# A change to a kernel

A Trainium2 kernel in Tile. Each change is traced through the code before it is run; then its result is given, and at the end why.

## The inputs

From the reference program:

~~~python
D_MODEL = 1024
BATCH = 1
SEQ = 512
DEPTH = 2
N_META = 16
CHUNK = 128
PAD_FRONT = (-N_META) % CHUNK
RET_HEADS = 4
RET_QK_DIM = D_MODEL // 8
RET_V_DIM = 2 * RET_QK_DIM
RET_QK_W = RET_HEADS * RET_QK_DIM
RET_V_W = RET_HEADS * RET_V_DIM
CONV_CH = D_MODEL
CONV_WIDTH = 31
MIX_IN_EVEN = 2 * RET_QK_W + 2 * RET_V_W + 2 * CONV_CH
MIX_OUT_EVEN = RET_V_W + CONV_CH
RET_DECAY_OFFSET = 5.0
ROPE_BASE = 10000.0
SB_HEADS = 16
SB_HEAD_DIM = D_MODEL // SB_HEADS
D_FF = 4 * D_MODEL
EPS = 1e-6
N_EVEN = (DEPTH + 1) // 2
N_ODD = DEPTH // 2
kernel_name = "hybrid_retention_conformer_stickbreaking_trunk"
_first_inputs = setup_inputs
_drawn_inputs = setup_inputs
def setup_inputs(seed: int = 0) -> dict:
    key = jax.random.key(seed)
    ks = jax.random.split(key, 17)
    nrm = lambda kk, shape, s: jax.random.normal(kk, shape, jnp.float32) * s
    return {
        "x": nrm(ks[0], (BATCH, SEQ, D_MODEL), 1.0),
        "meta": nrm(ks[1], (N_META, D_MODEL), 1.0),
        "norm_mix_g": 1.0 + nrm(ks[2], (DEPTH, D_MODEL), 0.02),
        "norm_mlp_g": 1.0 + nrm(ks[3], (DEPTH, D_MODEL), 0.02),
        "even_w_in": nrm(ks[4], (N_EVEN, D_MODEL, MIX_IN_EVEN), D_MODEL ** -0.5),
        "even_ret_gn_g": 1.0 + nrm(ks[5], (N_EVEN, RET_HEADS, RET_V_DIM), 0.02),
        "even_conv_w": nrm(ks[6], (N_EVEN, CONV_WIDTH, CONV_CH), CONV_WIDTH ** -0.5),
        "even_conv_b": nrm(ks[7], (N_EVEN, CONV_CH), 0.01),
        "even_conv_ln_g": 1.0 + nrm(ks[8], (N_EVEN, CONV_CH), 0.02),
        "even_conv_ln_b": nrm(ks[9], (N_EVEN, CONV_CH), 0.01),
        "even_w_out": nrm(ks[10], (N_EVEN, MIX_OUT_EVEN, D_MODEL), MIX_OUT_EVEN ** -0.5),
        "odd_w_qkv": nrm(ks[11], (N_ODD, D_MODEL, 3 * D_MODEL), D_MODEL ** -0.5),
        "odd_q_norm_g": 1.0 + nrm(ks[12], (N_ODD, SB_HEAD_DIM), 0.02),
        "odd_k_norm_g": 1.0 + nrm(ks[13], (N_ODD, SB_HEAD_DIM), 0.02),
        "odd_w_o": nrm(ks[14], (N_ODD, D_MODEL, D_MODEL), D_MODEL ** -0.5),
        "mlp_w1": nrm(ks[15], (DEPTH, D_MODEL, D_FF), D_MODEL ** -0.5),
        "mlp_w2": nrm(ks[16], (DEPTH, D_FF, D_MODEL), D_FF ** -0.5),
    }
def setup_inputs(seed=0):
    import zlib
    import numpy as np
    out = dict(_first_inputs(seed))
    spreads = {}
    factors = {'norm_mlp_g': 2.674,
     'even_ret_gn_g': 6.556,
     'even_conv_b': 6.871,
     'even_conv_ln_g': 5.792,
     'even_conv_ln_b': 8.0,
     'odd_q_norm_g': 8.0,
     'odd_k_norm_g': 8.0}
    for name, (base, spread) in spreads.items():
        noise = np.random.default_rng([zlib.crc32(name.encode()), seed]).standard_normal(out[name].shape)
        drawn = base * np.exp(spread * noise) if base else spread * noise
        out[name] = __import__('jax').numpy.asarray(drawn.astype(out[name].dtype))
    for name, factor in factors.items():
        out[name] = (out[name] * factor).astype(out[name].dtype)
    return out
def setup_inputs(seed=0):
    import zlib
    import numpy as np
    out = dict(_drawn_inputs(seed))
    spreads = {}
    factors = {'even_ret_gn_g': 32.522,
     'even_conv_ln_g': 33.714,
     'even_conv_ln_b': 47.635,
     'odd_q_norm_g': 200.0,
     'odd_k_norm_g': 200.0,
     'norm_mlp_g': 2.932,
     'odd_w_qkv': 4.457,
     'odd_w_o': 4.507}
    for name, (base, spread) in spreads.items():
        noise = np.random.default_rng([zlib.crc32(name.encode()), seed]).standard_normal(out[name].shape)
        drawn = base * np.exp(spread * noise) if base else spread * noise
        out[name] = __import__('jax').numpy.asarray(drawn.astype(out[name].dtype))
    for name, factor in factors.items():
        out[name] = (out[name] * factor).astype(out[name].dtype)
    return out
~~~

## The kernel

This version passes the check below.

~~~python
import math
from contextlib import ExitStack
import numpy as np
import concourse.bass as bass
import concourse.tile as tile
from concourse import mybir
from concourse._compat import with_exitstack
F32 = mybir.dt.float32
F32R = mybir.dt.float32r
BF16 = mybir.dt.bfloat16
AF = mybir.ActivationFunctionType
ALU = mybir.AluOpType
PSUM = bass.MemoryType.PSUM
P = 128
SEQ = 512
NMETA = 16
T = SEQ + NMETA
HT = T // 2
D = 1024
NK = D // P
DFF = 4 * D
TAPS = 31
EPS = 1e-6
RH = 4
SBH = 16
PC_NORM = 0
PC_QN = PC_NORM + 4 * NK
PC_KN = PC_QN + 1
PC_CONVW = PC_KN + 1
PC_CONVB = PC_CONVW + NK * TAPS
PC_LNG = PC_CONVB + NK
PC_LNB = PC_LNG + NK
PC_GN = PC_LNB + NK
NPC = PC_GN + NK
CC_ID = 0
CC_ONE = CC_ID + P
CC_BLK = CC_ONE + P
CC_CAUS = CC_BLK + P
CC_COS = CC_CAUS + P
CC_SIN = CC_COS + T
CC_MASK = CC_SIN + T
CC_KDEC = CC_MASK + RH * P
CC_S = CC_KDEC + RH
CC_S2 = CC_S + RH
NCC = CC_S2 + RH
RET_LOGG = [math.log1p(-(2.0 ** (-5.0 - h))) for h in range(RH)]
RET_GC = [math.exp(P * lg) for lg in RET_LOGG]
DBG = None
KA = 6
def unit_order():
    units = []
    for j in range(NK):
        units += [("w_in", 0, 4096 + j * P), ("w_in", 0, 3072 + j * P)]
    for h in range(RH):
        units += [("w_in", 0, 512 + h * P), ("w_in", 0, h * P)]
        units += [("w_in", 0, 1024 + h * 256 + e * P) for e in range(2)]
        units += [("w_in", 0, 2048 + h * 256 + e * P) for e in range(2)]
    for part in range(2):
        units += [("w_out", part * D, m * P) for m in range(NK)]
    units += mlp_units(0)
    for p in range(8):
        units += [("w_qkv", 0, 2 * D + p * P), ("w_qkv", 0, D + p * P), ("w_qkv", 0, p * P)]
    units += [("w_oa", 0, m * P) for m in range(NK)]
    units += [("w_ob", KA * P, m * P) for m in range(0, NK, NK // (NK - KA))]
    units += mlp_units(1)
    return units
MLP_STEPS = [(1, 0), (1, 1), (2, 0), (1, 2), (2, 1), (1, 3), (2, 2), (2, 3)]
def mlp_units(layer):
    units = []
    for which, c in MLP_STEPS:
        for m in range(NK):
            if which == 1:
                units.append((f"w1_{layer}", 0, c * D + m * P))
            else:
                units.append((f"w2_{layer}", c * D, m * P))
    return units
@with_exitstack
def trunk(ctx, tc, xT, wts, par, con, out):
    nc = tc.nc
    pool = lambda name, **kw: ctx.enter_context(tc.tile_pool(name=name, **kw))
    cp = pool("const", bufs=1)
    wp = pool("wts", bufs=2)
    sp = pool("small", bufs=2)
    act = pool("act", bufs=1)
    def psums():
        st = ExitStack()
        return (st, st.enter_context(tc.tile_pool(name="pmm", bufs=2, space=PSUM)),
                st.enter_context(tc.tile_pool(name="pax", bufs=3, space=PSUM)),
                st.enter_context(tc.tile_pool(name="pst", bufs=1, space=PSUM)))
    psum, pmm, pax, pst = psums()
    ca = cp.tile([P, CC_COS], F32, name="ca")
    nc.scalar.dma_start(ca, con[:, :CC_COS])
    pt = cp.tile([P, PC_CONVW], F32, name="pt")
    nc.scalar.dma_start(pt, par[:, :PC_CONVW])
    ident = ca[:, CC_ID:CC_ID + P]
    ones = ca[:, CC_ONE:CC_ONE + P]
    col = lambda c: pt[:, c:c + 1]
    mcol = lambda c: ptm[:, c - PC_CONVW:c - PC_CONVW + 1]
    h = [act.tile([P, T], F32, name=f"h{m}") for m in range(NK)]
    for m in range(NK):
        nc.sync.dma_start(h[m], xT[m])
    state = {"unit": 0}
    order = unit_order()
    WB = 3
    def weights(what):
        u = state["unit"]
        assert order[u][0] == what, (order[u], what)
        state["unit"] = u + 1
        raw = wp.tile([P, NK, P], F32, tag="raw", name=f"raw{u}", bufs=3)
        nc.sync.dma_start(raw, wts[u])
        hi = wp.tile([P, NK, P], F32R, tag="whi", name=f"whi{u}", bufs=2)
        lo = wp.tile([P, NK, P], F32R, tag="wlo", name=f"wlo{u}", bufs=2)
        nc.scalar.copy(hi, raw)
        eng = nc.gpsimd if what == "w_in" else nc.vector
        eng.tensor_tensor(lo, raw, hi.bitcast(F32), ALU.subtract)
        return hi, lo
    def two(ap):
        return ap.rearrange("p (a b) -> p a b", a=2)
    def gemm(what, x, n, ks=range(NK)):
        hi, lo = weights(what)
        ps = pmm.tile([P, 2, 512], F32, tag="mm", name=f"mm{state['unit']}")
        halves = [(0, HT), (1, HT)] if n == T else [(0, SEQ)]
        w = HT if n == T else SEQ
        last = len(ks) - 1
        for i, k in enumerate(ks):
            xh, xl = x[k]
            for t, (a, b) in enumerate(((hi, xh), (hi, xl), (lo, xh))):
                for hf, _ in halves:
                    nc.tensor.matmul(
                        ps[:, hf, :w], a[:, k, :], b[:, hf * w:hf * w + w],
                        start=(i == 0 and t == 0), stop=(i == last and t == 2),
                    )
        return ps[:, :, :HT] if n == T else ps[:, 0, :SEQ]
    def v2(ap, n):
        return two(ap) if n == T else ap
    def new_set(pl, tag, name):
        return [
            (pl.tile([P, T], F32R, tag=f"{tag}h{k}", name=f"{name}h{k}"),
             pl.tile([P, T], F32R, tag=f"{tag}l{k}", name=f"{name}l{k}"))
            for k in range(NK)
        ]
    def split(dst, src, n):
        nc.scalar.copy(dst[0][:, :n], src)
        nc.vector.tensor_tensor(dst[1][:, :n], src, dst[0][:, :n].bitcast(F32), ALU.subtract)
    def split_g(dst, src, g, n):
        nc.scalar.activation(dst[0][:, :n], src, AF.Copy, scale=g)
        nc.vector.scalar_tensor_tensor(
            dst[1][:, :n], src, g, dst[0][:, :n].bitcast(F32), ALU.mult, ALU.subtract)
    class Sum:
        def __init__(self, name, n):
            self.acc, self.name, self.n, self.i = None, name, n, 0
        def add(self, src):
            if self.acc is None:
                self.acc = src
                return
            new = sp.tile([P, T], F32, tag="sum", name=f"{self.name}s{self.i}")
            self.i += 1
            nc.gpsimd.tensor_tensor(new[:, :self.n], self.acc, src, ALU.add)
            self.acc = new[:, :self.n]
        def total(self, dst, scale, bias=0.0):
            w = HT if self.n == T else SEQ
            for hf in range(self.n // w):
                sl = slice(hf * w, hf * w + w)
                ps = pst.tile([P, 512], F32, tag="st", name=f"{self.name}ps{hf}")[:, :w]
                nc.tensor.matmul(ps, ones, self.acc[:, sl], start=True, stop=True)
                nc.vector.tensor_scalar(dst[:, sl], ps, scale, bias, ALU.mult, ALU.add)
    def square(src, n, name):
        sq = sp.tile([P, T], F32, tag="sq", name=name)
        nc.scalar.square(sq[:, :n], src) if hasattr(nc.scalar, "square") else nc.scalar.activation(sq[:, :n], src, AF.Square)
        return sq[:, :n]
    def rsqrt(dst, xv, shape, name, pl=None, tag="rs"):
        full = [P, shape[1]] if shape[1] < SEQ else [P, T]
        y0 = dst
        t = (pl or sp).tile(full, F32, tag=f"{tag}t", name=f"{name}t", bufs=1)[:, :shape[1]]
        nc.scalar.activation(y0, xv, AF.Abs_reciprocal_sqrt)
        nc.scalar.activation(t, y0, AF.Square)
        nc.vector.scalar_tensor_tensor(t, t, -0.5, xv, ALU.mult, ALU.mult)
        nc.vector.scalar_tensor_tensor(dst, t, 1.5, y0, ALU.add, ALU.mult)
    def rstd(sums, name, scaled=False, pl=None):
        n = sums.n
        xv = sp.tile([P, T], F32, tag="xv", name=f"{name}xv", bufs=1)
        sums.total(xv, 1.0 / D, EPS)
        rb = (pl or sp).tile([P, T], F32, tag="rb", name=f"{name}rb", bufs=1)
        rsqrt(rb[:, :n], xv[:, :n], [P, n], name)
        if scaled:
            nc.vector.tensor_scalar(xv[:, :n], xv[:, :n], EPS, None, ALU.mult)
            return rb, xv
        return rb
    poolA = ExitStack()
    actA = poolA.enter_context(tc.tile_pool(name="actA", bufs=1))
    mix = ExitStack()
    mp = mix.enter_context(tc.tile_pool(name="mix", bufs=1))
    mp2 = mix.enter_context(tc.tile_pool(name="mix2", bufs=2))
    ctm = mp.tile([P, NCC - CC_COS], F32, name="ctm")
    nc.scalar.dma_start(ctm, con[:, CC_COS:])
    ptm = mp.tile([P, NPC - PC_CONVW], F32, name="ptm")
    nc.scalar.dma_start(ptm, par[:, PC_CONVW:])
    ct = lambda c, n=1: ctm[:, c - CC_COS:c - CC_COS + n]
    setA = new_set(actA, "A", "xn")
    s = Sum("n0", T)
    for m in range(NK):
        split_g(setA[m], h[m], col(PC_NORM + m), T)
        s.add(square(h[m], T, f"n0q{m}"))
    rb0 = rstd(s, "n0")
    HW = T + TAPS - 1
    hdn = [mp.tile([P, HW], F32, name=f"hdn{j}") for j in range(NK)]
    def conv(j):
        acc = [mp2.tile([P, T], F32, tag=f"acc{e}", name=f"acc{j}_{e}", bufs=1) for e in range(2)]
        tap = lambda s: mcol(PC_CONVW + j * TAPS + TAPS - 1 - s)
        nc.vector.tensor_scalar(acc[0], hdn[j][:, 0:T], tap(0), mcol(PC_CONVB + j), ALU.mult, ALU.add)
        nc.vector.tensor_scalar(acc[1], hdn[j][:, 1:1 + T], tap(1), None, ALU.mult)
        for s in range(2, TAPS):
            a = acc[s % 2]
            nc.vector.scalar_tensor_tensor(a, hdn[j][:, s:s + T], tap(s), a, ALU.mult, ALU.add)
        nc.vector.tensor_tensor(hdn[j][:, :T], acc[0], acc[1], ALU.add)
        ysum.add(hdn[j][:, :T])
    ysum = Sum("ys", T)
    BIG = 20000
    def background(f, *a):
        keep = tc.cur_priority
        tc.cur_priority = state.setdefault("bg", keep + BIG)
        f(*a)
        state["bg"] = tc.cur_priority
        tc.cur_priority = keep
    def normed(ps, name):
        t = mp2.tile([P, T], F32, tag="xnf", name=name)
        nc.vector.tensor_tensor(two(t), ps, two(rb0), ALU.mult)
        return t
    for j in range(NK):
        nc.gpsimd.memset(hdn[j][:, T:], 0.0)
        t = normed(gemm("w_in", setA, T), f"gt{j}")
        sg = mp2.tile([P, T], F32, tag="sg", name=f"sg{j}")
        nc.scalar.activation(sg, t, AF.Sigmoid)
        nc.gpsimd.tensor_tensor(sg, sg, rb0, ALU.mult)
        pa = gemm("w_in", setA, T)
        nc.vector.tensor_tensor(two(hdn[j][:, :T]), pa, two(sg), ALU.mult)
        background(conv, j)
    setB = new_set(act, "B", "og")
    cos, sin = ct(CC_COS, T), ct(CC_SIN, T)
    for t in (cos, sin):
        nc.gpsimd.tensor_tensor(t, t, rb0, ALU.mult)
    CH = [(512, 16), (384, P), (256, P), (128, P), (0, P)]
    def rotary(ps, name):
        xs = mp2.tile([P, T], F32, tag="rox", name=f"{name}x")
        r = mp2.tile([P, T], F32, tag=name[0] + "r", name=f"{name}r")
        nc.scalar.copy(two(xs[0:64, :]), ps[64:128])
        nc.scalar.copy(two(xs[64:128, :]), ps[0:64])
        nc.vector.tensor_tensor(two(r), ps, two(cos), ALU.mult)
        nc.gpsimd.tensor_tensor(xs, xs, sin, ALU.mult)
        nc.gpsimd.tensor_tensor(r, r, xs, ALU.add)
        return r
    def retention(hd):
        kr = rotary(gemm("w_in", setA, T), f"k{hd}")
        qr = rotary(gemm("w_in", setA, T), f"q{hd}")
        vt = []
        for e in range(2):
            pv = gemm("w_in", setA, T)
            v = mp2.tile([P, T], F32, tag=f"vT{e}", name=f"vT{hd}_{e}", bufs=1)
            nc.vector.tensor_tensor(two(v), pv, two(rb0), ALU.mult)
            vt.append(v)
        gs = []
        for e in range(2):
            t = normed(gemm("w_in", setA, T), f"rgt{hd}_{e}")
            sg = mp2.tile([P, T], F32, tag="sg", name=f"rsg{hd}_{e}")
            nc.scalar.activation(sg, t, AF.Sigmoid)
            g = mp2.tile([P, T], F32, tag=f"gs{e}", name=f"gs{hd}_{e}", bufs=1)
            nc.vector.scalar_tensor_tensor(g, t, mcol(PC_GN + 2 * hd + e), sg, ALU.mult, ALU.mult)
            gs.append(g)
        kdec = ct(CC_KDEC + hd)
        mask = ct(CC_MASK + hd * P, P)
        mv = mp2.tile([P, 5, 2], F32, tag="mv", name=f"mv{hd}", bufs=1)
        nc.gpsimd.memset(mv, 1.0)
        os_ = []
        Pst = None
        for c, (c0, n) in enumerate(CH):
            cs = slice(c0, c0 + n)
            pv = pax.tile([P, 512], F32, tag="ax", name=f"pv{hd}_{c}")
            for e in range(2):
                nc.tensor.transpose(pv[:n, e * P:(e + 1) * P], vt[e][:, cs], ident)
            nc.tensor.transpose(pv[:n, 2 * P:3 * P], kr[:, cs], ident)
            vk = mp2.tile([P, 2 * P], F32, tag="vk", name=f"vk{hd}_{c}")
            nc.scalar.copy(vk[:n], pv[:n, :2 * P])
            kt = mp2.tile([P, P], F32, tag="kt", name=f"kt{hd}_{c}")
            nc.scalar.activation(kt[:n], pv[:n, 2 * P:3 * P], AF.Copy, scale=kdec[:n])
            po = pax.tile([P, 512], F32, tag="ax", name=f"po{hd}_{c}")
            nc.tensor.matmul(po[:n, 256:256 + n], kr[:, cs], qr[:, cs], start=True, stop=True)
            st = mp2.tile([P, P], F32, tag="st", name=f"st{hd}_{c}")
            nc.vector.tensor_tensor(st[:n, :n], po[:n, 256:256 + n], mask[:n, :n], ALU.mult)
            nc.tensor.matmul(po[:n, :256], st[:n, :n], vk[:n], start=True, stop=Pst is None)
            if Pst is not None:
                nc.tensor.matmul(po[:n, :256], qr[:, cs], Pst, start=False, stop=True)
            bs = mp2.tile([P, 6], F32, tag="bs", name=f"bs{hd}_{c}")
            nc.vector.bn_stats(bs[:n], po[:n, :256])
            nc.vector.bn_aggr(mv[:n, c, :], bs[:n])
            o = mp2.tile([P, 256], F32, tag=f"o{c}", name=f"o{hd}_{c}", bufs=1)
            nc.scalar.copy(o[:n], po[:n, :256])
            os_.append(o)
            if c < 4:
                pk = pax.tile([P, 512], F32, tag="ax", name=f"pk{hd}_{c}")
                nc.tensor.matmul(pk[:, :256], kt[:n], vk[:n], start=True, stop=True)
                new = mp2.tile([P, 256], F32, tag="P", name=f"P{hd}_{c}")
                if Pst is None:
                    nc.vector.tensor_copy(new, pk[:, :256])
                else:
                    nc.vector.scalar_tensor_tensor(new, Pst, RET_GC[hd], pk[:, :256], ALU.mult, ALU.add)
                Pst = new
        sc = ct(CC_S + hd)
        sc2 = ct(CC_S2 + hd)
        xv = mp2.tile([P, 5], F32, tag="gxv", name=f"gxv{hd}")
        nc.vector.tensor_scalar(xv, mv[:, :, 1], sc2, EPS, ALU.mult, ALU.add)
        rs = mp2.tile([P, 5], F32, tag="grs", name=f"grs{hd}")
        rsqrt(rs, xv, [P, 5], f"gn{hd}", mp2, "gn")
        nc.vector.tensor_scalar(rs, rs, sc, None, ALU.mult)
        for c, (c0, n) in enumerate(CH):
            nc.vector.tensor_scalar(os_[c][:n], os_[c][:n], mv[:n, c, 0:1], rs[:n, c:c + 1], ALU.subtract, ALU.mult)
        for e in range(2):
            es = slice(e * P, (e + 1) * P)
            pt_ = pax.tile([P, 512], F32, tag="ax", name=f"pt{hd}_{e}")
            px_ = pax.tile([P, 512], F32, tag="ax", name=f"px{hd}_{e}")
            for c, (c0, n) in enumerate(CH):
                d = px_[:, :NMETA] if c == 0 else pt_[:, c0:c0 + P]
                nc.tensor.transpose(d, os_[c][:n, es], ident[:n, :n])
            og = mp2.tile([P, T], F32, tag="xnf", name=f"og{hd}_{e}")
            nc.vector.tensor_tensor(og[:, :SEQ], pt_, gs[e][:, :SEQ], ALU.mult)
            nc.vector.tensor_tensor(og[:, SEQ:], px_[:, :NMETA], gs[e][:, SEQ:], ALU.mult)
            split(setB[2 * hd + e], og, T)
    def conv_norm():
        mu = mp2.tile([P, T], F32, tag="mu", name="mu", bufs=1)
        ysum.total(mu, 1.0 / D)
        s = Sum("ln", T)
        for j in range(NK):
            y = hdn[j][:, :T]
            nc.vector.tensor_tensor(y, y, mu, ALU.subtract)
            s.add(square(y, T, f"lnq{j}"))
        return rstd(s, "ln", pl=mp2)
    for hd in range(RH):
        if hd == RH - 1:
            rl = conv_norm()
        retention(hd)
    for m in range(NK):
        ps = gemm("w_out", setB, T)
        nc.vector.tensor_tensor(two(h[m]), ps, two(h[m]), ALU.add)
    setC = new_set(actA, "A", "cv")
    for j in range(NK):
        y = hdn[j][:, :T]
        sg = mp2.tile([P, T], F32, tag="sg", name=f"lsg{j}")
        tt = mp2.tile([P, T], F32, tag="xnf", name=f"ltt{j}")
        nc.vector.tensor_tensor(y, y, rl, ALU.mult)
        nc.scalar.activation(sg, y, AF.Sigmoid, scale=mcol(PC_LNG + j), bias=mcol(PC_LNB + j))
        nc.gpsimd.tensor_scalar(tt, y, mcol(PC_LNG + j), mcol(PC_LNB + j), ALU.mult, ALU.add)
        nc.vector.tensor_tensor(tt, tt, sg, ALU.mult)
        split(setC[j], tt, T)
    def residual(what, x, n, norm=None, xset=None, name="", keep=True):
        s = Sum(name, n) if norm is not None else None
        for m in range(NK):
            ps = gemm(what, x, n)
            nc.vector.tensor_tensor(v2(h[m][:, :n], n), ps, v2(h[m][:, :n], n), ALU.add)
            if norm is not None:
                split_g(xset[m], h[m][:, :n], col(PC_NORM + norm * NK + m), n)
                s.add(square(h[m][:, :n], n, f"{name}q{m}"))
        return s
    setD = new_set(act, "B", "x1")
    s = residual("w_out", setC, T, 2, setD, "n1")
    mix.close()
    if DBG:
        DBG("h_mix0", h)
    def mlp(layer, x, s, n, mine, after):
        rb = rstd(s, f"m{layer}")
        with tc.tile_pool(name=f"mlp{layer}", bufs=1) as pl, tc.tile_pool(name=f"mlpt{layer}", bufs=2) as pt2:
            hid = {}
            res = None
            for which, c in MLP_STEPS:
                if which == 1:
                    hid[c] = new_set(*(mine if c % 2 == 0 else (pl, "C")), f"hid{layer}{c}")
                    for m in range(NK):
                        ps = gemm(f"w1_{layer}", x, n)
                        r = pt2.tile([P, T], F32, tag="r", name=f"r{layer}{c}{m}")[:, :n]
                        q = pt2.tile([P, T], F32, tag="q", name=f"q{layer}{c}{m}")[:, :n]
                        nc.vector.scalar_tensor_tensor(v2(r, n), ps, 0.0, v2(rb[:, :n], n), ALU.max, ALU.mult)
                        dh, dl = hid[c][m]
                        nc.scalar.activation(dh[:, :n], r, AF.Square)
                        nc.scalar.activation(q, r, AF.Square)
                        nc.vector.tensor_tensor(dl[:, :n], q, dh[:, :n].bitcast(F32), ALU.subtract)
                elif c < 3:
                    residual(f"w2_{layer}", hid[c], n)
                else:
                    res = after(hid[c])
        return res
    setE = None
    def after0(x):
        nonlocal setE
        setE = new_set(act, "B", "x2")
        return residual("w2_0", x, T, 1, setE, "n2")
    s = mlp(0, setD, s, T, (actA, "A"), after0)
    if DBG:
        DBG("h_l0", h)
    rb, e2 = rstd(s, "n2", True)
    poolA.close()
    psum.close()
    att = ExitStack()
    ap1 = att.enter_context(tc.tile_pool(name="att1", bufs=1))
    ap2 = att.enter_context(tc.tile_pool(name="att2", bufs=2))
    attp = ExitStack()
    pqk = attp.enter_context(tc.tile_pool(name="pqk", bufs=3, space=PSUM))
    pat = attp.enter_context(tc.tile_pool(name="pat", bufs=4, space=PSUM))
    NQ, MW = 4, 32
    zero = ap1.tile([P, 1], F32, name="zero")
    nc.gpsimd.memset(zero, 0.0)
    blk = ca[:, CC_BLK:CC_BLK + P]
    caus = ap1.tile([P, P], BF16, name="caus")
    nc.vector.tensor_copy(caus, ca[:, CC_CAUS:CC_CAUS + P])
    idb = ap1.tile([P, P], BF16, name="idb")
    nc.vector.tensor_copy(idb, ident)
    Eb = [ap1.tile([P, T - P * q], F32, name=f"E{q}") for q in range(NQ)]
    for q in range(NQ):
        nc.gpsimd.memset(Eb[q][:, 0:1], 1.0)
    Wm = [ap1.tile([P, NQ, 2, MW], F32, name=f"Wm{b}") for b in range(2)]
    vT = ap1.tile([P, T + MW], F32, name="vT")
    nc.gpsimd.memset(vT[:, T:], 0.0)
    KQ = [256, 256, 384, 512]
    wTh = [ap1.tile([P, KQ[k]], F32R, name=f"wTh{k}") for k in range(4)]
    wTl = [ap1.tile([P, KQ[k]], F32R, name=f"wTl{k}") for k in range(4)]
    mTh = ap1.tile([P, SEQ], F32R, name="mTh")
    mTl = ap1.tile([P, SEQ], F32R, name="mTl")
    vm = [ap1.tile([P, 2, 2, 64], F32R, name=f"vm{b}") for b in range(2)]
    for t in (wTh[0][:, P:], wTl[0][:, P:], mTh, mTl, vm[0], vm[1]):
        nc.gpsimd.memset(t.bitcast(F32), 0.0)
    for t in Wm:
        nc.gpsimd.memset(t, 0.0)
    oT = [ap1.tile([P, SEQ], F32, name=f"oT{p}") for p in range(8)]
    def gemm_parts(what, x, n, ks=range(NK), w=None):
        hi, lo, at = w or (*weights(what), 0)
        state["part"] = state.get("part", 0) + 1
        width = HT if n == T else SEQ
        parts = []
        for hf in range(n // width):
            ps = pqk.tile([P, 512], F32, tag="qk", name=f"qk{state['part']}_{hf}")
            parts.append((slice(hf * width, hf * width + width), ps[:, :width]))
        for i, k in enumerate(ks):
            xh, xl = x[k]
            for t, (a, b) in enumerate(((hi, xh), (hi, xl), (lo, xh))):
                for sl, ps in parts:
                    nc.tensor.matmul(ps, a[:, at + i, :], b[:, sl], start=(i == 0 and t == 0), stop=(i == len(ks) - 1 and t == 2))
        return parts
    def bank(name, tag="at", bufs=None):
        return pat.tile([P, 512], F32, tag=tag, name=name, bufs=bufs)
    pe = bank("pe2", "qs", 1)
    for q in range(NQ):
        nc.tensor.matmul(pe[:, q:q + 1], s.acc[:, q * P:(q + 1) * P], ones[:, 0:1], start=True, stop=True)
    e2t = ap1.tile([P, NQ, 2], F32, name="e2t")
    for a in range(2):
        nc.vector.tensor_scalar(e2t[:, :, a], pe[:, :NQ], EPS / D, EPS * EPS, ALU.mult, ALU.add)
    def queries(p):
        (_, ps), = gemm_parts("w_qkv", setE, SEQ)
        raw = sp.tile([P, T], F32, tag="sum", name=f"qraw{p}")[:, :SEQ]
        nc.scalar.copy(raw, ps)
        hl = ap1.tile([P, 2, SEQ], F32R, tag="qhl", name=f"qhl{p}")
        nc.scalar.activation(hl[:, 0], raw, AF.Copy, scale=col(PC_QN))
        nc.vector.scalar_tensor_tensor(hl[:, 1], raw, col(PC_QN), hl[:, 0].bitcast(F32), ALU.mult, ALU.subtract)
        pq = bank(f"pq{p}", "qs", 1)
        for q in range(NQ):
            nc.tensor.transpose(pq[:, q * P:(q + 1) * P], raw[:, q * P:(q + 1) * P], ident)
        sq = sp.tile([P, T], F32, tag="sq", name=f"qsq{p}")[:, :SEQ]
        nc.scalar.activation(sq, pq, AF.Square)
        xv = ap2.tile([P, NQ, 2], F32, tag="qxv", name=f"qxv{p}")
        nc.vector.tensor_reduce(xv, sq.rearrange("p (q a d) -> p q a d", q=NQ, a=2), mybir.AxisListType.X, ALU.add)
        nc.vector.scalar_tensor_tensor(xv, xv, 1.0 / 64, e2t, ALU.mult, ALU.add)
        y = ap2.tile([P, NQ, 2], F32, tag="qy", name=f"qy{p}")
        t = ap2.tile([P, NQ, 2], F32, tag="qt", name=f"qt{p}")
        nc.scalar.activation(y, xv, AF.Abs_reciprocal_sqrt)
        nc.vector.tensor_tensor(t, y, y, ALU.mult)
        nc.vector.scalar_tensor_tensor(t, t, -0.5, xv, ALU.mult, ALU.mult)
        nc.vector.scalar_tensor_tensor(y, t, 1.5, y, ALU.add, ALU.mult)
        ys = ap2.tile([P, 2, NQ, 2], F32, tag="qs", name=f"qs{p}")
        nc.vector.tensor_scalar(ys[:, 0], y, -0.125, None, ALU.mult)
        nc.vector.tensor_scalar(ys[:, 1], y, 0.125, None, ALU.mult)
        return hl, ys
    def keys(p):
        raw = sp.tile([P, T], F32, tag="sum", name=f"kraw{p}")
        xv = ap1.tile([P, T], F32, tag="hxv", name=f"kxv{p}")
        sq = sp.tile([P, T], F32, tag="sq", name=f"ksq{p}")
        parts = gemm_parts("w_qkv", setE, T)
        for sl, ps in parts:
            nc.scalar.copy(raw[:, sl], ps)
        nc.gpsimd.tensor_tensor(sq, raw, raw, ALU.mult)
        for sl, ps in parts:
            pq = bank(f"pk{p}{sl.start}", "qs", 1)[:, :HT]
            nc.tensor.matmul(pq, blk, sq[:, sl], start=True, stop=True)
            nc.vector.scalar_tensor_tensor(xv[:, sl], pq, 1.0 / 64, e2[:, sl], ALU.mult, ALU.add)
        y = ap1.tile([P, T], F32, tag="hy", name=f"ky{p}")
        rsqrt(y, xv, [P, T], f"k{p}")
        nc.vector.scalar_tensor_tensor(y, raw, col(PC_KN), y, ALU.mult, ALU.mult)
        hl = ap1.tile([P, 2, T], F32R, tag="khl", name=f"khl{p}")
        nc.scalar.copy(hl[:, 0], y)
        nc.vector.tensor_tensor(hl[:, 1], y, hl[:, 0].bitcast(F32), ALU.subtract)
        return hl
    def pair_qkv(p):
        for sl, ps in gemm_parts("w_qkv", setE, T):
            nc.vector.tensor_tensor(vT[:, sl], ps, rb[:, sl], ALU.mult)
        nc.gpsimd.tensor_copy(vT[:, SEQ + MW:], vT[:, SEQ:T])
        vs = ap2.tile([P, 4, 2, 2, 64], F32R, tag="vs", name=f"vs{p}")
        pk = bank(f"pv{p}", "qs", 1)
        for c in range(4):
            nc.tensor.transpose(pk[:, c * P:(c + 1) * P], vT[:, c * P:(c + 1) * P], ident)
        pk4 = pk.rearrange("p (c a d) -> p c a d", c=4, a=2)
        nc.scalar.copy(vs[:, :, :, 0, :], pk4)
        nc.vector.tensor_tensor(vs[:, :, :, 1, :], pk4, vs[:, :, :, 0, :].bitcast(F32), ALU.subtract)
        pm = bank(f"pm{p}", "qs", 1)
        nc.tensor.transpose(pm[:MW + NMETA, 0:P], vT[:, SEQ:], ident)
        m = vm[p % 2]
        for a in range(2):
            r = slice(32 * a, 32 * a + NMETA)
            src = pm[r, a * 64:(a + 1) * 64]
            nc.scalar.copy(m[r, a, 0, :], src)
            nc.vector.tensor_tensor(m[r, a, 1, :], src, m[r, a, 0, :].bitcast(F32), ALU.subtract)
        k = keys(p)
        q, ys = queries(p)
        Q2, K2 = [], []
        for a in range(2):
            rows = slice(64 * a, 64 * a + 64)
            q2 = ap2.tile([P, 2, SEQ], F32R, tag=f"Q2{a}", name=f"Q2_{p}{a}")
            k2 = ap2.tile([P, T], F32R, tag=f"K2{a}", name=f"K2_{p}{a}")
            for hf in range(2):
                dst = slice(64 * hf, 64 * hf + 64)
                nc.sync.dma_start(q2[dst].bitcast(F32), q[rows].bitcast(F32))
                nc.sync.dma_start(k2[dst].bitcast(F32), k[rows, hf].bitcast(F32))
            Q2.append(q2)
            K2.append(k2)
        return Q2, K2, ys, vs, m
    def weights_of(p, a, Q2, K2, ys, wm):
        Ws = []
        for q in range(NQ):
            n = T - P * q
            nx = n - NMETA
            E = Eb[q]
            W = ap2.tile([P, nx], F32, tag=f"W{q}", name=f"W{p}{a}{q}", bufs=1)
            kp = ap2.tile([P, n], F32, tag=f"kp{q}", name=f"kp{p}{a}{q}", bufs=1)
            sg = ap2.tile([P, n], F32, tag=f"sp{q}", name=f"sp{p}{a}{q}", bufs=1)
            if q == 0:
                parts = [(0, HT, 0), (HT, HT, 0)]
            else:
                w = max(n, 256)
                parts = [(T - w, w, w - n)]
            off = 0
            for i, (k0, w, skip) in enumerate(parts):
                pz = bank(f"pz{p}{a}{q}{i}")
                for t in range(2):
                    nc.tensor.matmul(pz[:, :w], Q2[a][:, t, q * P:(q + 1) * P], K2[a][:, k0:k0 + w],
                                     start=(t == 0), stop=(t == 1 and i > 0))
                if i == 0:
                    nc.tensor.matmul(pz[:, skip:skip + P], idb, caus, start=False, stop=True)
                m = w - skip
                nc.scalar.activation(kp[:, off:off + m], pz[:, skip:w], AF.Sigmoid, scale=ys[:, 0, q, a:a + 1])
                nc.scalar.activation(sg[:, off:off + m], pz[:, skip:w], AF.Sigmoid, scale=ys[:, 1, q, a:a + 1])
                off += m
            nc.vector.tensor_tensor_scan(E[:, 1:n], kp[:, :n - 1], zero.to_broadcast([P, n - 1]), 1.0, ALU.mult, ALU.add)
            nc.vector.tensor_tensor(W, sg[:, :nx], E[:, :nx], ALU.mult)
            nc.gpsimd.tensor_tensor(wm[:, q, a, :NMETA], sg[:, nx:n], E[:, nx:n], ALU.mult)
            Ws.append(W)
        return Ws
    def values_of(p, a, Ws, vs):
        for kb in (3, 2, 1, 0):
            nq = (kb + 1) * P
            px = bank(f"pw{p}{a}{kb}")
            for q in range(kb + 1):
                nc.tensor.transpose(px[:, q * P:(q + 1) * P], Ws[q][:, (kb - q) * P:(kb - q + 1) * P], ident)
            nc.scalar.copy(wTh[kb][:, :nq], px[:, :nq])
            nc.vector.tensor_tensor(wTl[kb][:, :nq], px[:, :nq], wTh[kb][:, :nq].bitcast(F32), ALU.subtract)
        po = bank(f"po{p}{a}")
        for kb in (3, 2, 1, 0):
            for t, wt in enumerate((wTh, wTl)):
                nc.tensor.matmul(po[:, :KQ[kb]], vs[:, kb, a], wt[kb],
                                 start=(kb == 3 and t == 0), stop=False)
        return po
    def pair(p, Q2, K2, ys, vs, vmt):
        wm = Wm[p % 2]
        po = []
        for a in range(2):
            Ws = weights_of(p, a, Q2, K2, ys, wm)
            po.append(values_of(p, a, Ws, vs))
        pm = bank(f"pmt{p}")
        for q in range(NQ):
            nc.tensor.transpose(pm[:2 * MW, q * P:(q + 1) * P], wm[:, q], ident)
        nc.scalar.copy(mTh[:2 * MW], pm[:2 * MW])
        nc.vector.tensor_tensor(mTl[:2 * MW], pm[:2 * MW], mTh[:2 * MW].bitcast(F32), ALU.subtract)
        for a in range(2):
            for t, wt in enumerate((mTh, mTl)):
                nc.tensor.matmul(po[a], vmt[:, a], wt, start=False, stop=(t == 1))
            me, other = slice(64 * a, 64 * a + 64), slice(64 * (1 - a), 64 * (1 - a) + 64)
            tmp = ap2.tile([P, SEQ], F32, tag="otmp", name=f"otmp{p}{a}", bufs=1)
            nc.scalar.copy(tmp[me], po[a][other])
            nc.vector.tensor_tensor(oT[p][me], po[a][me], tmp[me], ALU.add)
    for p in range(8):
        pair(p, *pair_qkv(p))
    setO = new_set(act, "B", "oS")
    for p in range(8):
        split(setO[p], oT[p], SEQ)
    for m in range(NK):
        (_, ps), = gemm_parts("w_oa", setO, SEQ, range(KA))
        nc.vector.tensor_tensor(h[m][:, :SEQ], ps, h[m][:, :SEQ], ALU.add)
    att.close()
    poolA = ExitStack()
    actA = poolA.enter_context(tc.tile_pool(name="actA", bufs=1))
    setF = new_set(actA, "A", "x3")
    s = Sum("n3", SEQ)
    kb = NK - KA
    for m in range(NK):
        if m % (NK // kb) == 0:
            w = weights("w_ob")
        (_, ps), = gemm_parts("w_ob", setO, SEQ, range(KA, NK), (*w, m % (NK // kb) * kb))
        nc.vector.tensor_tensor(h[m][:, :SEQ], ps, h[m][:, :SEQ], ALU.add)
        split_g(setF[m], h[m][:, :SEQ], col(PC_NORM + 3 * NK + m), SEQ)
        s.add(square(h[m][:, :SEQ], SEQ, f"n3q{m}"))
    attp.close()
    psum, pmm, pax, pst = psums()
    def after1(x):
        for m in range(NK):
            ps = gemm("w2_1", x, SEQ)
            nc.vector.tensor_tensor(h[m][:, :SEQ], ps, h[m][:, :SEQ], ALU.add)
            nc.sync.dma_start(out[m], h[m][:, :SEQ])
    mlp(1, setF, s, SEQ, (act, "B"), after1)
    poolA.close()
    psum.close()
    assert state["unit"] == len(order)
def constants():
    f = np.float32
    c = np.zeros((P, NCC), f)
    half = 64
    inv = (f(10000.0) ** (-np.arange(half, dtype=f) / f(half))).astype(f)
    pos = (639 - np.arange(T)).astype(f)
    ang = (inv[:, None] * pos[None, :]).astype(f).astype(np.float64)
    c[:, CC_COS:CC_COS + T] = np.concatenate([np.cos(ang), np.cos(ang)])
    c[:, CC_SIN:CC_SIN + T] = np.concatenate([-np.sin(ang), np.sin(ang)])
    i = np.arange(P, dtype=np.float64)
    for hd, lg in enumerate(RET_LOGG):
        m = np.where(i[:, None] >= i[None, :], np.exp(lg * i)[:, None], 0.0) * P ** -0.5
        c[:, CC_MASK + hd * P:CC_MASK + (hd + 1) * P] = m
        c[:, CC_KDEC + hd] = np.exp(lg * (P + i)) * P ** -0.5
        c[:, CC_S + hd] = np.exp(-lg * i)
        c[:, CC_S2 + hd] = np.exp(-2 * lg * i)
    c[:, CC_ID:CC_ID + P] = np.eye(P)
    c[:, CC_ONE:CC_ONE + P] = 1.0
    c[:, CC_BLK:CC_BLK + P] = np.kron(np.eye(2), np.ones((64, 64)))
    c[:, CC_CAUS:CC_CAUS + P] = np.where(i[None, :] > i[:, None], 0.0, -1e30)
    return c
def layout(x, meta, norm_mix_g, norm_mlp_g, even_w_in, even_ret_gn_g, even_conv_w, even_conv_b,
           even_conv_ln_g, even_conv_ln_b, even_w_out, odd_w_qkv, odd_q_norm_g, odd_k_norm_g,
           odd_w_o, mlp_w1, mlp_w2):
    a = lambda v: np.asarray(v)
    tok = np.concatenate([a(meta), a(x)[0]])[::-1]
    xT = np.ascontiguousarray(tok.T.reshape(NK, P, T))
    mats = {"w_in": a(even_w_in)[0], "w_out": a(even_w_out)[0], "w_qkv": a(odd_w_qkv)[0], "w_o": a(odd_w_o)[0]}
    for layer in range(2):
        mats[f"w1_{layer}"] = a(mlp_w1)[layer]
        mats[f"w2_{layer}"] = a(mlp_w2)[layer]
    order = unit_order()
    wts = np.empty((len(order), P, NK, P), np.float32)
    for u, (name, r, c) in enumerate(order):
        if name == "w_ob":
            kb = NK - KA
            m = mats["w_o"][r:, c:c + D // kb].reshape(kb, P, NK // kb, P)
            wts[u] = m.transpose(1, 2, 0, 3).reshape(P, NK, P)
        else:
            wts[u] = mats["w_o" if name == "w_oa" else name][r:r + D, c:c + P].reshape(NK, P, P).transpose(1, 0, 2)
    cols = lambda v: a(v).reshape(-1, NK, P).transpose(2, 0, 1).reshape(P, -1)
    par = np.concatenate([
        cols(norm_mix_g), cols(norm_mlp_g),
        np.concatenate([a(odd_q_norm_g)[0]] * 2)[:, None], np.concatenate([a(odd_k_norm_g)[0]] * 2)[:, None],
        a(even_conv_w)[0].reshape(TAPS, NK, P).transpose(2, 1, 0).reshape(P, -1),
        cols(even_conv_b), cols(even_conv_ln_g), cols(even_conv_ln_b), cols(even_ret_gn_g),
    ], axis=1)
    assert par.shape == (P, NPC)
    return {"xT": xT, "wts": wts, "par": np.ascontiguousarray(par), "con": constants()}
def build(arrays):
    import concourse.bacc as bacc
    nc = bacc.Bacc("TRN2", target_bir_lowering=False, num_devices=1)
    ins = {n: nc.dram_tensor(n, v.shape, F32, kind="ExternalInput").ap() for n, v in arrays.items()}
    out = nc.dram_tensor("out", (NK, P, SEQ), F32, kind="ExternalOutput").ap()
    with tile.TileContext(nc) as tc:
        trunk(tc, ins["xT"], ins["wts"], ins["par"], ins["con"], out)
    return nc
def kernel(**inputs):
    from concourse.bass_utils import run_bass_kernel_spmd
    arrays = layout(**inputs)
    nc = build(arrays)
    r = run_bass_kernel_spmd(nc, [arrays], core_ids=[0]).results[0]["out"]
    r = np.asarray(r).reshape(D, SEQ)
    return np.ascontiguousarray(r.T[::-1])[None]
~~~

## The check

Each version is built for the chip and then run in the instruction-level simulator with its race detector on. The run must end, and the outputs must be finite and agree with the reference within bounds. A version can fail by a data race, a semaphore race, a deadlock, NaN or inf, wrong values, a read of memory that it has not written, or a refusal by the build. The simulator fills memory that was never written with NaN and refuses most reads of bytes that still belong to an earlier tile. Tile gives a tile its slot at its first write; tiles of one tag take their slots in the order in which the code first writes them, while other ready work may be reordered; a deadlock over slots is found when the kernel is built.

## Change 1, to the kernel above

~~~diff
--- before.py
+++ after.py
@@ -51,10 +51,12 @@
     units = []
     for j in range(NK):
         units += [("w_in", 0, 4096 + j * P), ("w_in", 0, 3072 + j * P)]
-    for h in range(RH):
-        units += [("w_in", 0, 512 + h * P), ("w_in", 0, h * P)]
-        units += [("w_in", 0, 1024 + h * 256 + e * P) for e in range(2)]
-        units += [("w_in", 0, 2048 + h * 256 + e * P) for e in range(2)]
+    for h in range(RH + 1):
+        if h < RH:
+            units += [("w_in", 0, 512 + h * P), ("w_in", 0, h * P)]
+            units += [("w_in", 0, 1024 + h * 256 + e * P) for e in range(2)]
+        if h > 0:
+            units += [("w_in", 0, 2048 + (h - 1) * 256 + e * P) for e in range(2)]
     for part in range(2):
         units += [("w_out", part * D, m * P) for m in range(NK)]
     units += mlp_units(0)
@@ -111,7 +113,7 @@
         hi = wp.tile([P, NK, P], F32R, tag="whi", name=f"whi{u}", bufs=2)
         lo = wp.tile([P, NK, P], F32R, tag="wlo", name=f"wlo{u}", bufs=2)
         nc.scalar.copy(hi, raw)
-        eng = nc.gpsimd if what == "w_in" else nc.vector
+        eng = nc.gpsimd if u < 34 else nc.vector
         eng.tensor_tensor(lo, raw, hi.bitcast(F32), ALU.subtract)
         return hi, lo
     def two(ap):
@@ -258,14 +260,6 @@
             v = mp2.tile([P, T], F32, tag=f"vT{e}", name=f"vT{hd}_{e}", bufs=1)
             nc.vector.tensor_tensor(two(v), pv, two(rb0), ALU.mult)
             vt.append(v)
-        gs = []
-        for e in range(2):
-            t = normed(gemm("w_in", setA, T), f"rgt{hd}_{e}")
-            sg = mp2.tile([P, T], F32, tag="sg", name=f"rsg{hd}_{e}")
-            nc.scalar.activation(sg, t, AF.Sigmoid)
-            g = mp2.tile([P, T], F32, tag=f"gs{e}", name=f"gs{hd}_{e}", bufs=1)
-            nc.vector.scalar_tensor_tensor(g, t, mcol(PC_GN + 2 * hd + e), sg, ALU.mult, ALU.mult)
-            gs.append(g)
         kdec = ct(CC_KDEC + hd)
         mask = ct(CC_MASK + hd * P, P)
         mv = mp2.tile([P, 5, 2], F32, tag="mv", name=f"mv{hd}", bufs=1)
@@ -304,6 +298,16 @@
                 else:
                     nc.vector.scalar_tensor_tensor(new, Pst, RET_GC[hd], pk[:, :256], ALU.mult, ALU.add)
                 Pst = new
+        return mv, os_
+    def gated(hd, mv, os_):
+        gs = []
+        for e in range(2):
+            t = normed(gemm("w_in", setA, T), f"rgt{hd}_{e}")
+            sg = mp2.tile([P, T], F32, tag="sg", name=f"rsg{hd}_{e}")
+            nc.scalar.activation(sg, t, AF.Sigmoid)
+            g = mp2.tile([P, T], F32, tag=f"gs{e}", name=f"gs{hd}_{e}", bufs=1)
+            nc.vector.scalar_tensor_tensor(g, t, mcol(PC_GN + 2 * hd + e), sg, ALU.mult, ALU.mult)
+            gs.append(g)
         sc = ct(CC_S + hd)
         sc2 = ct(CC_S2 + hd)
         xv = mp2.tile([P, 5], F32, tag="gxv", name=f"gxv{hd}")
@@ -333,10 +337,14 @@
             nc.vector.tensor_tensor(y, y, mu, ALU.subtract)
             s.add(square(y, T, f"lnq{j}"))
         return rstd(s, "ln", pl=mp2)
-    for hd in range(RH):
+    held = None
+    for hd in range(RH + 1):
+        new = retention(hd) if hd < RH else None
         if hd == RH - 1:
             rl = conv_norm()
-        retention(hd)
+        if held:
+            gated(hd - 1, *held)
+        held = new
     for m in range(NK):
         ps = gemm("w_out", setB, T)
         nc.vector.tensor_tensor(two(h[m]), ps, two(h[m]), ALU.add)
@@ -676,7 +684,7 @@
     nc = bacc.Bacc("TRN2", target_bir_lowering=False, num_devices=1)
     ins = {n: nc.dram_tensor(n, v.shape, F32, kind="ExternalInput").ap() for n, v in arrays.items()}
     out = nc.dram_tensor("out", (NK, P, SEQ), F32, kind="ExternalOutput").ap()
-    with tile.TileContext(nc) as tc:
+    with tile.TileContext(nc, schedule_with_timeline_sim=True) as tc:
         trunk(tc, ins["xT"], ins["wts"], ins["par"], ins["con"], out)
     return nc
 def kernel(**inputs):
~~~

### Trace

1. The diff, hunk by hunk.
 - `unit_order`: the two gate units of head h-1 now follow head h's k, q, v, v units, and a fifth trip carries the last gates.
 - `weights`: the engine for `lo` is chosen by `u < 34`, touching tags `raw`, `whi`, `wlo`.
 - `retention`: the `gs` block is removed (tags `xnf`, `sg`, `gs0`, `gs1`), and `return mv, os_` is added.
 - `gated(hd, mv, os_)`: the gate block, the group norm, the in-place scaling of `os_`, and the transposes into `pt_`/`px_` (PSUM tag `ax`), `og` and `setB`.
 - The driver loop runs 5 trips, calls `retention(hd)` before `gated(hd - 1, ...)`, and places `conv_norm` between them at hd = 3.
 - `build`: `schedule_with_timeline_sim=True` is passed to the context.

2. Does the weight order match the consumers? Units 0 to 15 are the conv pairs. Head 0 takes 16 to 19. Head 1 takes 20 to 23, then head 0's gates take 24 and 25. Head 2 takes 26 to 29, with gates at 30 and 31. Head 3 takes 32 to 35, with gates at 36 and 37, and trip 4 takes 38 and 39. The code asks in the order `retention(0)`, `retention(1)`, `gated(0)`, and so on, ending with `gated(3)`. Columns are `2048 + (h - 1) * 256 + e * P`, the gates of the head passed as `hd - 1`. The assert compares only names, but the columns agree as well. The total stays 40.

3. Is `eng = nc.gpsimd if u < 34 else nc.vector` legal? Both forms subtract SBUF operands `raw` and `hi` into SBUF `lo`, so GpSimd meets no PSUM. Units 34 to 39 simply move to VectorE, with the same arithmetic. Nothing arises.

4. Are the new names defined? `new = retention(hd) if hd < RH else None` yields a tuple, and `held` starts as None, so trip 0 skips `gated`. Inside `retention`, `new` is a separate local. `gated` reads `mv`, `os_`, `rb0`, `setA`, `ident`, `CH`, all written earlier. `rl` is set at hd = 3, before its use after the loop. `setB[2 * hd + e]` is filled for all four heads before the first `w_out` gemm.

5. What now stays live across calls? `retention(0)` returns `mv0` and five tiles `o0_0` to `o0_4`. They are last read in `gated(0)`: `nc.vector.tensor_scalar(xv, mv[:, :, 1], sc2, ...)`, the in-place `os_[c][:n]` scaling, and `nc.tensor.transpose(d, os_[c][:n, es], ident[:n, :n])`. Between them the code now runs all of `retention(1)`. How many slots have those tags? `mv = mp2.tile([P, 5, 2], F32, tag="mv", ..., bufs=1)` has one, and `o = mp2.tile([P, 256], F32, tag=f"o{c}", ..., bufs=1)` has one per c. The explicit `bufs=1` overrides the pool's 2, and no hunk alters it. Two heads are live with one slot.

6. Does that only serialize, by letting `gated(0)` run ahead of the blocked writes? Other ready work may move, so `gated(0)`'s gemms, sigmoids and group norm need testing first. The `mm`, `raw`, `whi`, `wlo` tiles of units 24 and 25 follow those of units 20 to 23, and those four gemms need only `kr`, `qr` and `vT` slots. Those slots free once the head 0 chunk transposes and matmuls are done. So the gates and scaling of head 0 can possibly proceed. What remains are the transposes, the last readers of `o0_c`.

7. Those transposes write `pt_` and `px_`, with tag `ax` in `pax`, which has `bufs=3`. Tiles of one tag are first written in code order. The `ax` order after head 0's chunks is pv1_0, po1_0, pk1_0, pv1_1, po1_1, pk1_1, pv1_2, po1_2, pk1_2, pv1_3, po1_3, pk1_3, pv1_4, po1_4, and only then pt0_0 and px0_0. So `gated(0)` cannot write `pt_` until fourteen tiles of `retention(1)` have had slots, three at a time.

8. Trip c = 0 of `retention(1)`: pv1_0 takes a slot and is freed by `vk` and `kt`. po1_0 takes a slot; its readers are the mask product, `bn_stats` and `nc.scalar.copy(o[:n], po[:n, :256])`. That copy is the first write of `o1_0`, whose only slot belongs to `o0_0` until the `gated(0)` transposes finish. po1_0 therefore stays occupied. pk1_0 is freed by `tensor_copy(new, pk...)`.
 Trip c = 1: pv1_1 comes and goes. po1_1 waits in the same way for `o1_1` and stays. pk1_1 uses the last slot and frees it.
 Trip c = 2: pv1_2 passes through that slot. po1_2 takes it, and the first write to it (kr by qr) needs nothing blocked. Now all three `ax` slots hold po1_0, po1_1 and po1_2, none of which can be released. pk1_2 has no slot.

9. Could something break that ring? Freeing po1_0 needs `o1_0`, which needs `o0_0` released, which needs a transpose into px0_0, which needs an `ax` slot after pk1_2 and later tiles, which needs po1_0 freed. The ring closes with no outside edge. The last head would not matter, since trip 1 is the first to meet it.

10. A second blockage is independent of `o`. `nc.gpsimd.memset(mv, 1.0)` for head 1 waits for `mv0`, whose last reader is the scaling in `gated(0)`. If head 0's gate work runs ahead as in step 6, this one opens; it is not needed for the finding. The `o` ring stands in either case, because the transposes themselves need `ax`.

11. The remaining places. `gs0`/`gs1` and `gxv`/`grs` now live only inside `gated`, so their slots cause no overlap. `vT0`/`vT1` are freed inside `retention`. `conv_norm` after `retention(3)` uses tags `sum`, `sq`, `xv`, `st` and `mu`, and depends on the background `conv` as it did. What `schedule_with_timeline_sim` does is in no printed line; a different scheduling order cannot make one slot serve two live tiles, given first writes in tag order.

12. Weighing. Unit order, names and engine legality all hold. The fault is the depth-one `o{c}` buffers held over the next head's chunk loop, combined with the three ordered `ax` banks. It does not depend on timing, since every edge is a slot or an order edge. Tile releases only after all accessors, so stale data is not read or overwritten; instead the scheduler runs out of releasable slots. The forecast is a deadlock over slots, found when the kernel is built, during head 1 of the retention.

Verdict before the run: it deadlocks (chance of passing: 4 in 100).

### Result

The version deadlocked.

~~~text
DeadlockException: Deadlock detected!
Tile mv2_2530 (needed by I-2531, InstMemset from kernel.py::266) is waiting for a slot of tag 'mv' of pool 'mix2' (bufs=1); all of that tag's slots are held by mv1_2020.
Tile o1_0_2038 (needed by I-2039, InstTensorCopy from kernel.py::290) is waiting for a slot of tag 'o0' of pool 'mix2' (bufs=1); all of that tag's slots are held by o0_0_1688.
Tile o1_1_2061 (needed by I-2062, InstTensorCopy from kernel.py::290) is waiting for a slot of tag 'o1' of pool 'mix2' (bufs=1); all of that tag's slots are held by o0_1_1711.
Tile pk1_2_2086 (needed by I-2087, InstMatmult from kernel.py::294) is waiting for a slot of tag 'ax' of pool 'pax' (bufs=3); all of that tag's slots are held by po1_0_2030, po1_1_2052, po1_2_2075.
Tile o1_2_2084 (needed by I-2085, InstTensorCopy from kernel.py::290) is waiting for a slot of tag 'o2' of pool 'mix2' (bufs=1); all of that tag's slots are held by o0_2_1734.
Tile vT2_0_2471 (needed by I-2472, InstTensorTensor from kernel.py::261) is waiting for a slot of tag 'vT0' of pool 'mix2' (bufs=1); all of that tag's slots are held by vT1_0_1961.
Tile mm31_2648 (needed by I-2649, InstMatmult from kernel.py::131) is waiting for a slot of tag 'mm' of pool 'pmm' (bufs=2); all of that tag's slots are held by mm29_2422, mm30_2479.
Tile vT2_1_2528 (needed by I-2529, InstTensorTensor from kernel.py::261) is waiting for a slot of tag 'vT1' of pool 'mix2' (bufs=1); all of that tag's slots are held by vT1_1_2018.
Tile whi32_2804 (needed by I-2806, InstTensorCopy from kernel.py::115) is waiting for a slot of tag 'whi' of pool 'wts' (bufs=2); all of that tag's slots are held by whi30_2644, whi31_2705.
Tile raw35_2983 (needed by I-2984, InstDMACopy from kernel.py::112) is waiting for a slot of tag 'raw' of pool 'wts' (bufs=3); all of that tag's slots are held by raw32_2802, raw33_2864, raw34_2926.
If the tiles on a line above must be live at the same time, raise bufs= for their tag or give some of them another tag.
[cut]
~~~

## Trying a fix

Steps 8 and 9 found this ring: the `ax` line shows po1_0, po1_1 and po1_2 holding every bank while pk1_2 waits. Step 10's `mv` wait appears as well. Two heads' `mv` and `o{c}` overlap, so each tag needs two slots.

~~~diff
--- before.py
+++ after.py
@@ -263,5 +263,5 @@
         kdec = ct(CC_KDEC + hd)
         mask = ct(CC_MASK + hd * P, P)
-        mv = mp2.tile([P, 5, 2], F32, tag="mv", name=f"mv{hd}", bufs=1)
+        mv = mp2.tile([P, 5, 2], F32, tag="mv", name=f"mv{hd}", bufs=2)
         nc.gpsimd.memset(mv, 1.0)
         os_ = []
@@ -287,5 +287,5 @@
             nc.vector.bn_stats(bs[:n], po[:n, :256])
             nc.vector.bn_aggr(mv[:n, c, :], bs[:n])
-            o = mp2.tile([P, 256], F32, tag=f"o{c}", name=f"o{hd}_{c}", bufs=1)
+            o = mp2.tile([P, 256], F32, tag=f"o{c}", name=f"o{hd}_{c}", bufs=2)
             nc.scalar.copy(o[:n], po[:n, :256])
             os_.append(o)
~~~

Head 1 fills second slots, so its `po` banks drain before `gated(0)`, which frees head 0's slots before `retention(2)`. Two slots suffice because only adjacent heads overlap. The tiles add 5 x 1024 bytes plus at most 64 for `mv` per partition. Counted with 32-byte padding, the mixing stage rises from 205088 to 210272 bytes, against about 212992 usable by the Trainium skill's SBUF page. That narrow margin and the unprinted scheduling option are the remaining risks. Chance of passing: 85 in 100.

The patched version passed the check.

The run confirms that two slots for both tags let the build and the check pass. The patch cures the fault and keeps the delayed gates; it gives up about 5 KiB per partition and was not run on a chip. "Step 10's `mv` wait" is wrong: the message shows `mv2` behind `mv1`, not head 1 behind `mv0`. "each tag needs two slots" is unproven for `mv`, since no run left `mv` at one slot beside two slots per `o{c}`.

## Why change 1 failed

The deciding rule is that tiles of one tag are first written in code order; it comes from the check's statement. Two slots per `o{c}` let head 1's copies run before head 0's transposes, which removes the ring's edge over the `o{c}` slots. Before the change, one `retention` call did both halves, so each head's transposes preceded the next head's chunk loop in code.

On a chip. The build stops while the instructions are being ordered, so no program exists and nothing reaches a chip.

The trace in hindsight. Steps 5, 7, 8 and 9 decided it: one slot per `o{c}`, fourteen `ax` tiles of head 1 ahead of `pt0_0` and `px0_0`, and a stop at the third chunk.

Step 6 is false where it says "those four gemms need only `kr`, `qr` and `vT` slots": `rotary` also writes tag `rox`. Its "Those slots free once the head 0 chunk transposes and matmuls are done" names a wait that head 1 does not meet for `kr` and `qr`, which have two slots each; of the three kinds, head 1 waits on head 0 only for those of `vT0` and `vT1`. Step 7 lists `pt0_0` before `px0_0`, but the trip c = 0 writes `px_` first, so `px0_0` leads; both still come after the fourteen. Step 11's list of tags for `conv_norm` leaves out `rb` and `rst`, which does not bear on the ring.

Two doubts are settled. Step 6's gate work did run ahead, since `mm29` and `mm30` are units 28 and 29, past 24 and 25. Step 10's block opened in the failing version: `mv1` holds the slot, so `mv0` had been released.

To carry over. When a change delays a stage past the next iteration's producer, check each tile carried across for its own `bufs`, then check whether its last reader needs a slot of a tag that the producer fills first in code order.
